# A change to a kernel

A Trainium2 kernel in raw Bass for eight cores. Each change is traced through the code before it is run; then its result is given, and at the end why.

## The inputs

From the reference program:

~~~python
D_MODEL = 1024
BATCH = 1
SEQ = 512
DEPTH = 1
CHUNK = 64
Q_BLOCK = 128
DSA_WIDTH = D_MODEL // 2
DSA_HEAD_DIM = 64
DSA_HEADS = DSA_WIDTH // DSA_HEAD_DIM
IDX_HEADS = 8
IDX_DIM = 64
TOPK_MAX = 256
HG_WIDTH = D_MODEL - DSA_WIDTH
HG_DK = 128
HG_HEADS = HG_WIDTH // HG_DK
HG_DV = HG_WIDTH // HG_HEADS
D_FF = ((8 * D_MODEL // 3 + 255) // 256) * 256
ALPHA = (2.0 * DEPTH) ** 0.25
BETA = (8.0 * DEPTH) ** -0.25
LN_EPS = 1e-5
RMS_EPS = 1e-6
SPLIT_SIZES = (DSA_WIDTH, DSA_WIDTH, DSA_WIDTH, IDX_HEADS * IDX_DIM, IDX_DIM, IDX_HEADS,
               HG_HEADS * HG_DK, HG_HEADS * HG_DK, HG_WIDTH, HG_WIDTH)
D_PROJ = sum(SPLIT_SIZES)
kernel_name = "hybrid_dsa_hgrn2_deepnorm_block"
_drawn_inputs = setup_inputs
def setup_inputs(seed: int = 0) -> dict:
    key = jax.random.key(seed)
    keys = jax.random.split(key, 16)
    f32 = jnp.float32
    x = jax.random.normal(keys[0], (BATCH, SEQ, D_MODEL), f32)
    col_scale = []
    for j, s in enumerate(SPLIT_SIZES):
        col_scale.append(jnp.full((s,), BETA if j in (2, 8) else 1.0, f32))
    col_scale = jnp.concatenate(col_scale)
    w_in = jax.random.normal(keys[1], (DEPTH, D_MODEL, D_PROJ), f32) * (D_MODEL ** -0.5) * col_scale
    w_out = jax.random.normal(keys[2], (DEPTH, D_MODEL, D_MODEL), f32) * (D_MODEL ** -0.5) * BETA
    hg_lb_logits = 0.1 * jax.random.normal(keys[3], (DEPTH + 1, HG_HEADS * HG_DK), f32)
    hg_norm_g = 1.0 + 0.02 * jax.random.normal(keys[4], (DEPTH, HG_WIDTH), f32)
    ln1_g = 1.0 + 0.02 * jax.random.normal(keys[5], (DEPTH, D_MODEL), f32)
    ln1_b = 0.02 * jax.random.normal(keys[6], (DEPTH, D_MODEL), f32)
    w_gate = jax.random.normal(keys[7], (DEPTH, D_MODEL, D_FF), f32) * (D_MODEL ** -0.5) * BETA
    w_up = jax.random.normal(keys[8], (DEPTH, D_MODEL, D_FF), f32) * (D_MODEL ** -0.5) * BETA
    w_down = jax.random.normal(keys[9], (DEPTH, D_FF, D_MODEL), f32) * (D_FF ** -0.5) * BETA
    ln2_g = 1.0 + 0.02 * jax.random.normal(keys[10], (DEPTH, D_MODEL), f32)
    ln2_b = 0.02 * jax.random.normal(keys[11], (DEPTH, D_MODEL), f32)
    return {"x": x, "w_in": w_in, "w_out": w_out, "hg_lb_logits": hg_lb_logits,
            "hg_norm_g": hg_norm_g, "ln1_g": ln1_g, "ln1_b": ln1_b, "w_gate": w_gate,
            "w_up": w_up, "w_down": w_down, "ln2_g": ln2_g, "ln2_b": ln2_b}
def setup_inputs(seed=0):
    import zlib
    import numpy as np
    out = dict(_drawn_inputs(seed))
    spreads = {}
    factors = {'hg_lb_logits': 3.249,
     'hg_norm_g': 8.0,
     'ln1_g': 2.694,
     'ln1_b': 2.732,
     'ln2_g': 2.921,
     'ln2_b': 2.83}
    for name, (base, spread) in spreads.items():
        noise = np.random.default_rng([zlib.crc32(name.encode()), seed]).standard_normal(out[name].shape)
        drawn = base * np.exp(spread * noise) if base else spread * noise
        out[name] = __import__('jax').numpy.asarray(drawn.astype(out[name].dtype))
    for name, factor in factors.items():
        out[name] = (out[name] * factor).astype(out[name].dtype)
    return out
~~~

## The kernel

This version passes the check below. Parts that the changes do not touch are left out, as marked.

~~~python
from contextlib import ExitStack
import concourse.bass as bass
from concourse import mybir
F32 = mybir.dt.float32
F32R = mybir.dt.float32r
I32 = mybir.dt.int32
ALU = mybir.AluOpType
ACT = mybir.ActivationFunctionType
CORES = 8
P = 128
SEQ, D = 512, 1024
OWN = SEQ // CORES
PRIOR = SEQ - OWN
TILES = SEQ // P
KT = D // P
HEADS, DH = 8, 64
PAIRS = HEADS // 2
TOPK = 128
HG = 4
CH = 64
PRIOR_CHUNKS = PRIOR // CH
FF = 2816
FT = FF // P
ALPHA = 2.0 ** 0.25
LN_EPS, RMS_EPS = 1e-5, 1e-6
IDX_SCALE = (64 ** -0.5) * (8 ** -0.5)
NEG = -3.0e38
TAKEN = -3.4e38
FAR = -1.0e30
LEVELS = [32, 16, 8, 4, 2, 1]
NL = len(LEVELS)
assert OWN == CH == DH
CHUNKS = [(c, min(512, FF - c)) for c in range(0, FF, 512)]
IQ, HQ, DQ, HGATE = range(4)
OWN_COLUMNS = ((1536, 2120), (0, 3656))
OUT_TILES = [4, 5, 6, 7, 0, 1, 2, 3]
FFN_TILES = [0, 1, 4, 5, 2, 3, 6, 7]
def ffn_tiles(c):
    return 2 * 512 // CHUNKS[c][1]
SLABS = ([("in", "ik", 2048, 72)]
# ... lines 41 to 49 left out
NS = len(SLABS)
NDOWN = FT // 2
SPLIT = [n for n, s in enumerate(SLABS) if s[0] in ("in", "x")]
OWN_SLABS = [n for n, s in enumerate(SLABS) if s[0] == "own"]
VALUE0 = SLABS.index(("value", 3144, 0))
OUT0 = SLABS.index(("out", 0))
DOWN0 = SLABS.index(("down", 0))
FFN_SLABS = [[n for n, s in enumerate(SLABS) if s[:2] == ("ffn", c)] for c in range(len(CHUNKS))]
RING = 11
DECAYED, LOGITS, TURNED = "decayed", "logits", "turned"
USED = list(range(NS))
FREED = [(s, None) for s in range(RING)]
# ... lines 62 to 71 left out
PLACES = RING + 8
def slot_of(n):
    return FREED[n][0]
def loaded(n):
    return 16 * sum(1 for m in range(n + 1) if slot_of(m) == slot_of(n))
UNITS = [(k, u, SLABS[n][1]) for k, n in enumerate(SPLIT) for u in range(2 if SLABS[n][3] == 256 else 1)]
OF_KIND = {kind: [j for j, v in enumerate(UNITS) if v[2] == kind] for _, _, kind in UNITS}
NU = len(UNITS)
IK_BANK, IW_BANK = 4, 5
MIX_BANK, DOWN_BANK = 5, 6
FIRST = [(0, 1), (1, 2), (2, 4), (4, 6), (6, 8)]
PIECE_OF = [i for i, (a, b) in enumerate(FIRST) for _ in range(a, b)]
X1T_BANK = (7, 4, 2, 3)
AT_BANK = [2 * (h // 4) + h % 2 for h in range(HEADS)]
AT_HALF = [(0, 1, 1, 0)[h % 4] for h in range(HEADS)]
def slab_arrays(w_in, w_out, w_gate, w_up, w_down):
    import numpy as np
    rows = {"in": w_in[0].reshape(KT, P, -1), "out": w_out[0].reshape(KT, P, -1), "gate": w_gate[0].reshape(KT, P, -1),
            "up": w_up[0].reshape(KT, P, -1), "down": w_down[0].reshape(FT, P, -1)}
    made = {"in": [], "ik": [], "out": [], "ffn": [], "down": []}
    def beside(a, b):
        return np.stack([a, b], axis=1).transpose(2, 0, 1, 3).reshape(P, -1)
    for s in SLABS:
# ... lines 95 to 114 left out
def array_of(n):
    def name(m):
        kind = SLABS[m][0]
        return "ik" if SLABS[m][1] == "ik" else "in" if kind in ("own", "value") else kind
    return name(n), sum(1 for m in range(n) if name(m) == name(n))
def build(nc, first, x_own, absent, columns, ln1_g, ln1_b, ln2_g, ln2_b, slabs, out):
    with ExitStack() as ctx:
        def sem(name):
            return ctx.enter_context(nc.semaphore(name))
        top = [16512]
        def at(name, shape, dt, offset):
            return nc.alloc_sbuf_tensor_at(name, shape, dt, offset=offset)
        def keep(name, shape, dt=F32):
            size = 4
            for s in shape[1:]:
                size *= s
            t = at(name, shape, dt, top[0])
            top[0] += (size + 31) // 32 * 32
            assert top[0] <= 229344, (name, top[0])
            return t
        ctx.enter_context(nc.sbuf_tensor("arena", [P, 52000], F32))
        ident = keep("ident", [P, P])
        level_mask = keep("level_mask", [P, NL, CH // 2], I32)
        dist = keep("dist", [P, SEQ])
        gone = keep("gone", [P, SEQ])
        neg_slope = keep("neg_slope", [P, PAIRS])
# ... lines 141 to 150 left out
        rsum = keep("rsum", [P, PAIRS])
        rinv = keep("rinv", [P, PAIRS])
        chunk_sum = keep("chunk_sum", [P, HG, PRIOR_CHUNKS])
        stats = keep("stats", [P, 2, 2, 6])
        moments = keep("moments", [P, 2, 2])
        rstd = keep("rstd", [P, 2])
        eps_ln = keep("eps_ln", [P, 1])
# ... lines 158 to 160 left out
        xT_hi = keep("xT_hi", [P, KT, SEQ], F32R)
# ... lines 162 to 174 left out
        GT = keep("GT", [P, HG, SEQ])
# ... lines 176 to 194 left out
        AT = keep("AT", [P, TILES, HG, OWN])
# ... lines 196 to 198 left out
        hgT = keep("hgT", [P, HG, OWN])
        aT = keep("aT", [P, PAIRS, OWN])
# ... lines 201 to 208 left out
        E = at("E", [P, NL, HG, OWN], F32, yT_at)
# ... lines 210 to 215 left out
        x1 = at("x1", [P, 512], F32, hq_at + 2048)
        o_n = at("o_n", [P, 2, P], F32, score_at)
        o_sq = at("o_sq", [P, 2, P], F32, score_at + 1024)
        x1n = at("x1n", [P, 512], F32, hq_at)
        x1T = at("x1T", [P, KT, OWN], F32, xo_at)
        g1, b1, g2, b2 = (at(t, [P, 512], F32, w_hi_at + 8192 + 2048 * i) for i, t in enumerate(("g1", "b1", "g2", "b2")))
        silu_n = at("silu_n", [P, 2, 512], F32, v_at)
        h_n = at("h_n", [P, 2, 512], F32, v_at + 4096)
        hT = at("hT", [P, FT, OWN], F32, kk_at)
        more = [at(f"more{i}", [P, 2048], F32, offset) for i, offset in enumerate(
            [G_at, kT_at, yT_at, bm_at] + [xT_at + 8192 * i for i in range(4)])]
        ps = ctx.enter_context(nc.psum_tensor("ps", [P, 8, 512], F32))
# ... lines 228 to 230 left out
        small_loaded, gone_loaded, res_loaded, par_loaded = (
            sem(s) for s in ("small_loaded", "gone_loaded", "res_loaded", "par_loaded"))
        hf_done, hf_out, iw_done = sem("hf_done"), sem("hf_out"), sem("iw_done")
        hi_done, lo_done, slab_used = sem("hi_done"), sem("lo_done"), sem("slab_used")
        const_step, ident_ready, consts_ready = sem("const_step"), sem("ident_ready"), sem("consts_ready")
        xT_hi_done, xT_lo_done, xo_ready = (sem(s) for s in ("xT_hi_done", "xT_lo_done", "xo_ready"))
        unit_done, unit_out = sem("unit_done"), sem("unit_out")
        own_copied, own_ps, own_out = sem("own_copied"), sem("own_ps"), sem("own_out")
# ... lines 239 to 254 left out
        hg_scaled, r_step = sem("hg_scaled"), sem("r_step")
        qk_done, masked, exp_done, rinv_done, normed = (
            sem(s) for s in ("qk_done", "masked", "exp_done", "rinv_done", "normed"))
        pT_done, pT_out, pv_done, aT_out = sem("pT_done"), sem("pT_out"), sem("pv_done"), sem("aT_out")
        res_step, ln_step, ln_norm = sem("res_step"), sem("ln_step"), sem("ln_norm")
        stats_done, stats_spread = sem("stats_done"), sem("stats_spread")
        x1T_ps, x1T_act, x1T_dve, x1_step = sem("x1T_ps"), sem("x1T_act"), sem("x1T_dve"), sem("x1_step")
        silu_done, h_done, h_ps, hT_out = (sem(s) for s in ("silu_done", "h_done", "h_ps", "hT_out"))
        last_step, stored = sem("last_step"), sem("stored")
        block = ctx.enter_context(nc.Block())
        def raw(n):
            s = slot_of(n)
            return ring[:, s, :] if s < RING else more[s - RING][:]
        def wait_slab(eng, n):
            eng.wait_ge(slab_loaded[slot_of(n)], loaded(n))
        def wait_used(eng, n):
            if n == SPLIT[0]:
                eng.wait_ge(iw_done, 1)
            elif n in SPLIT:
                eng.wait_ge(unit_done, sum(1 for k, _, _ in UNITS if SPLIT[k] <= n))
            else:
                eng.wait_ge(slab_used, sum(1 for m in range(n + 1) if m not in SPLIT))
        def ik_raw(n):
            return raw(n)[:, 0:KT * 72].rearrange("p (k c) -> p k c", c=72)[:, :, 0:DH]
        def ik_parts(w):
            v = w.rearrange("p (k c) -> p k c", c=P)
            return v[:, :, 0:DH], v[:, :, DH:P]
        def unit_bank(j):
            return IK_BANK if UNITS[j][2] == "ik" else j % 2
        def blocks(t, m):
            v = t.rearrange("p h (b t) -> p (h b) t", t=2 * m)
            return v[:, :, 0:m], v[:, :, m:2 * m]
        @block.sync
        def _(sp):
            def load(n):
                before = FREED[n][1]
                if before == DECAYED:
                    sp.wait_ge(kd_mul, 1)
                elif before == LOGITS:
                    sp.wait_ge(qk_done, 2)
                elif before == TURNED:
                    sp.wait_ge(pT_done, PAIRS)
                elif before is not None:
                    wait_used(sp, before)
                name, row = array_of(n)
                size = slabs[name].shape[2]
                sp.dma_start(raw(n)[:, 0:size], slabs[name][row]).then_inc(slab_loaded[slot_of(n)], 16)
            for i, (a, b) in enumerate(FIRST):
                sp.dma_start(first_raw[:, a:b, :], first[:, a:b, :]).then_inc(first_loaded[i], 16)
            sp.dma_start(small_t[:], columns).then_inc(small_loaded, 16)
            own_rows, parameters = ([n for n, f in enumerate(FREED[:NS]) if f[1] == e] for e in (LOGITS, VALUE0 + 1))
            for n in range(OWN_SLABS[KT // 2]):
                load(n)
            sp.dma_start(gone[0:OWN, :], absent.partition_broadcast(OWN).rearrange("p a s -> p (a s)")
                         ).then_inc(gone_loaded, 16)
            for n in range(OWN_SLABS[KT // 2], own_rows[0]):
                load(n)
            for n in range(own_rows[0], parameters[0]):
                load(n)
            sp.wait_ge(unit_done, OF_KIND["y"][3] + 1)
            sp.dma_start(x1[:], x_own).then_inc(res_loaded, 16)
            for t, v in ((g1, ln1_g), (b1, ln1_b), (g2, ln2_g), (b2, ln2_b)):
                for half in range(2):
                    sp.dma_start(t[OWN * half:OWN * (half + 1), :],
                                 v[:, 512 * half:512 * (half + 1)].partition_broadcast(OWN).rearrange("p a d -> p (a d)")
                                 ).then_inc(par_loaded, 16)
            for n in range(parameters[0], NS):
                load(n)
            sp.wait_ge(last_step, 2)
            sp.dma_start(out[:, 0:256], x1[:, 0:256]).then_inc(stored, 16)
            sp.wait_ge(stored, 32)
        @block.tensor
        def _(pe):
            mm, turn = nc.tensor.matmul, nc.tensor.transpose
            def three(o, a_hi, a_lo, b_hi, b_lo, first, end):
                mm(o, a_hi, b_hi, start=first, stop=False)
                mm(o, a_hi, b_lo, start=False, stop=False)
                return mm(o, a_lo, b_hi, start=False, stop=end)
            def keep_warm(count):
                for _ in range(count):
                    mm(ps[:, 1, 0:P], ident[:], ident[:], start=True, stop=True)
            def unit(j, tiles=range(KT)):
                k, u, kind = UNITS[j]
                s = slot_of(SPLIT[k])
                pe.wait_ge(lo_done, k + 1)
                if kind == "dk":
                    pe.wait_ge(hf_out, HG)
                if j >= 2:
                    pe.wait_ge(unit_out, j - 1)
                hi, lo = w_hi[:, k % 2, :], ring_lo[:, s, :]
                if kind == "y":
                    pe.wait_ge(A_lo_done, 1)
                    for part in range(2):
                        for i in range(TILES):
                            c = slice(i * 512 + (2 * u + part) * P, i * 512 + (2 * u + part + 1) * P)
                            last = three(ps[:, j % 2, 256 * part:256 * part + 256], hi[:, c], lo[:, c],
                                         AT_hi[:, i, :], AT_lo[:, i, :], i == 0, i == TILES - 1)
                elif kind == "ik":
                    for kt in range(KT):
                        both = ik_w[:, kt * P:(kt + 1) * P]
                        mm(ps[:, IK_BANK, :], both, xT_hi[:, kt, :], start=kt == 0, stop=False)
                        last = mm(ps[:, IK_BANK, :], both, xT_lo[:, kt, :], start=False, stop=kt == KT - 1)
                elif kind == "dv":
                    for part in range(2):
                        i = 2 * u + part
                        for kt in range(KT):
                            c = slice(kt * 256, kt * 256 + 256)
                            last = three(ps[:, j % 2, 256 * part:256 * part + 256], xT_hi[:, kt, i * P:(i + 1) * P],
                                         xT_lo[:, kt, i * P:(i + 1) * P], hi[:, c], lo[:, c], kt == 0, kt == KT - 1)
                else:
                    for kt in tiles:
                        c = slice((2 * kt + u) * P, (2 * kt + u + 1) * P)
                        last = three(ps[:, j % 2, :], hi[:, c], lo[:, c], xT_hi[:, kt, :], xT_lo[:, kt, :],
                                     kt == 0, kt == KT - 1)
                if KT - 1 in tiles:
                    last.then_inc(unit_done, 1)
# ... lines 371 to 387 left out
            def index_weights():
                wait_slab(pe, SPLIT[0])
                pe.wait_ge(xo_ready, 1)
                for kt in range(KT):
                    last = mm(ps[0:OWN, IW_BANK, 0:8], xo[:, kt, :], raw(SPLIT[0])[:, kt * 72 + DH:kt * 72 + 72],
                              start=kt == 0, stop=kt == KT - 1)
                last.then_inc(iw_done, 1)
            def beside(o_bank, n, cols, rows, first, end):
                wait_slab(pe, n)
                for kk, stationary in enumerate(rows):
                    for half in range(2):
                        last = mm(ps[OWN * half:OWN * (half + 1), o_bank, 0:cols], stationary,
                                  raw(n)[:, (2 * kk + half) * cols:(2 * kk + half + 1) * cols],
                                  start=first and kk == 0, stop=end and kk == len(rows) - 1)
                last.then_inc(slab_used, 1)
            def own_products(p, parts=range(KT // 2)):
                pe.wait_ge(xo_ready, 1)
                if p:
                    pe.wait_ge(own_copied, p)
                else:
                    pe.wait_ge(hf_out, HG)
                for i in parts:
                    beside(2, OWN_SLABS[p * KT // 2 + i], 512, [xo[:, kt, :] for kt in (2 * i, 2 * i + 1)],
                           i == 0, i == KT // 2 - 1)
            def own_turned(p):
                pe.wait_ge(own_copied, p + 1)
                if p:
                    pe.wait_ge(own_out, HQ + 1)
                for g in range(4):
                    last = turn(ps[:, 3, g * P:(g + 1) * P], own_n[:, g * P:(g + 1) * P], ident[:])
                last.then_inc(own_ps, 1)
            def four_heads(keys, h0, done):
                for h in range(h0, h0 + 4):
                    a, b = DH * (h % 2), OWN * AT_HALF[h]
                    last = mm(ps[b:b + OWN, 4 + AT_BANK[h], :], own_q[a:a + DH, h // 2, :], keys(a, h // 2),
                              start=True, stop=True)
                last.then_inc(done, 1)
            def index():
                pe.wait_ge(iq_step, 5)
                pe.wait_ge(ik_lo_done, 1)
                pe.wait_ge(iw_ready, 1)
                for g in range(PAIRS):
                    two = iq_parts[:, g, :, :]
                    mm(ps[:, 4 + g, :], two, ik_hi[:], start=True, stop=False)
                    mm(ps[:, 4 + g, :], two, ik_lo[:], start=False, stop=True).then_inc(idx_done, 1)
            def prior_scores():
                pe.wait_ge(kd_mul, 1)
                pe.wait_ge(qg_mul, 1)
                pe.wait_ge(acc_done, PAIRS)
                for i in range(TILES):
                    rows = min(P, PRIOR - P * i)
                    for h in range(HG):
                        c = 256 * (i % 2) + OWN * h
                        last = mm(ps[0:rows, 4 + i // 2, c:c + OWN], kkT[:, h, P * i:P * i + rows], qgT[:, h, :],
                                  start=True, stop=True)
                last.then_inc(prior_ps, 1)
            def levels():
# ... lines 445 to 449 left out
                for l, m in enumerate(LEVELS):
                    bank, c = (6, 256 + 128 * l) if l < 2 else (7, 128 * (l - 2))
                    for h in range(HG):
                        X = E[:, l, h, :]
# ... lines 454 to 471 left out
            def turn_values():
                pe.wait_ge(o_normed, 2)
                for g in range(2):
                    last = turn(ps[:, 6, 256 + g * P:256 + (g + 1) * P], o_n[:, g, :], ident[:])
                last.then_inc(o_turned, 1)
            def logits():
                pe.wait_ge(own_out, DQ + 1)
                pe.wait_ge(unit_out, OF_KIND["dk"][3] + 1)
                pe.wait_ge(prior_out, 1)
                pe.wait_ge(A_step, 1 + NL)
                for h0 in (0, 4):
                    four_heads(lambda a, g: kT[a:a + DH, g, :], h0, qk_done)
            def turn_p(g):
                pe.wait_ge(normed, g + 1)
                if g >= 2:
                    pe.wait_ge(pT_out, g - 1)
                for j in range(TILES):
                    last = turn(ps[:, 2 + g % 2, j * P:(j + 1) * P], probs[:, g, j * P:(j + 1) * P], ident[:])
                last.then_inc(pT_done, 1)
            def weighted_values(g):
                pe.wait_ge(pT_out, 2 * (g // 2) + 2)
                bank = 4 if g < 2 else 7
                pe.wait_ge(masked, 1 if g < 2 else PAIRS)
                pe.wait_ge(unit_out, OF_KIND["dv"][1 if g < 2 else 3] + 1)
                for j in range(TILES):
                    for h in (2 * g, 2 * g + 1):
                        b, q = OWN * (h % 2), OWN * AT_HALF[h]
                        last = mm(ps[b:b + OWN, bank, (g % 2) * OWN:(g % 2 + 1) * OWN], vN[:, j, h * DH:(h + 1) * DH],
                                  pT[:, AT_BANK[h], j, q:q + OWN], start=(j == 0), stop=(j == TILES - 1))
                last.then_inc(pv_done, 1)
            def mix(i):
                if i == 0:
                    pe.wait_ge(masked, PAIRS)
                    pe.wait_ge(r_step, 1)
                if i >= 2:
                    pe.wait_ge(aT_out, i - 1)
                beside(MIX_BANK, OUT0 + i, 512, [(hgT if i < 2 else aT)[:, kt % 4, :] for kt in OUT_TILES[2 * i:2 * i + 2]],
                       i == 0, i == KT // 2 - 1)
            pe.wait_ge(ident_ready, 1)
            keep_warm(7)
            dk, dv, y = (OF_KIND[kind] for kind in ("dk", "dv", "y"))
# ... lines 513 to 537 left out
            turn_p(3)
            weighted_values(0)
            weighted_values(1)
            unit(dv[3])
            mix(0)
            weighted_values(2)
            weighted_values(3)
# ... lines 545 to 548 left out
            for k in range(4):
                if k % 2 == 0:
                    pe.wait_ge(ln_norm, k // 2 + 1)
                turn(ps[:, X1T_BANK[k], 0:P], x1n[:, k * P:(k + 1) * P], ident[:]).then_inc(x1T_ps, 1)
            def ffn(c):
                if c >= 2:
                    pe.wait_ge(h_done, c - 1)
                n, slabs_of = ffn_tiles(c), FFN_SLABS[c]
                for i, m in enumerate(slabs_of):
                    tiles = FFN_TILES[n * i:n * i + n]
                    if c == 0:
                        pe.wait_ge(x1T_act, i + 1)
                        pe.wait_ge(x1T_dve, i + 1)
                    beside(c % 2, m, CHUNKS[c][1], [x1T[:, kt, :] for kt in tiles], i == 0, i == len(slabs_of) - 1)
            def turn_hidden(c):
                pe.wait_ge(h_done, c + 1)
                if c >= 2:
                    pe.wait_ge(hT_out, c - 1)
                for b in range(CHUNKS[c][1] // P):
                    last = turn(ps[:, 4 + c % 2, OWN * b:OWN * (b + 1)], h_n[OWN:P, c % 2, b * P:(b + 1) * P],
                                ident[OWN:P, OWN:P])
                last.then_inc(h_ps, 1)
            for c in range(len(CHUNKS)):
                ffn(c)
                if c:
                    turn_hidden(c - 1)
            for q in range(NDOWN):
                if q == 1:
                    turn_hidden(len(CHUNKS) - 1)
                pe.wait_ge(hT_out, (2 * q + 1) // 4 + 1)
                beside(DOWN_BANK, DOWN0 + q, 512, [hT[:, f, :] for f in (2 * q, 2 * q + 1)], q == 0, q == NDOWN - 1)
        @block.scalar
        def _(act):
            def cp(o, i, scale=1.0):
                return nc.scalar.activation(o, i, ACT.Copy, scale=scale)
            def split_hi(k):
                n = SPLIT[k]
                wait_slab(act, n)
                if k >= 3:
                    wait_used(act, SPLIT[k - 2])
                elif k:
                    act.wait_ge(hf_done, HG)
                if SLABS[n][1] == "ik":
                    ins = cp(ik_parts(ik_w[:])[0], ik_raw(n))
                else:
                    ins = cp(w_hi[:, k % 2, :], raw(n))
                ins.then_inc(hi_done, 1)
            for i, (a, b) in enumerate(FIRST):
                act.wait_ge(first_loaded[i], 16)
                cp(hf_hi[:, a:b, :], hf_raw[:, a:b, :]).then_inc(first_hi, 1)
                for kt in range(a, b):
                    cp(xT_hi[:, kt, :], x_raw[:, kt, :]).then_inc(xT_hi_done, 1)
            split_hi(0)
            act.wait_ge(lb_step, 2)
            nc.scalar.activation(lb_e[:], lb_e[:], ACT.Exp).then_inc(lb_exp, 1)
            def out_of(j):
                k, u, kind = UNITS[j]
                act.wait_ge(unit_done, j + 1)
                g = OF_KIND[kind].index(j)
                src = ps[:, unit_bank(j), :]
                if kind == "ik":
                    cp(ik2[0:OWN, :], src[0:OWN, :])
                    cp(half_sum[0:OWN, :], src[OWN:P, :]).then_inc(unit_out, 1)
                elif kind == "dk":
                    cp(kT[:, g, :], src).then_inc(unit_out, 1)
                elif kind == "dv":
                    c = 256 * (g // 2)
                    if g == 0:
                        act.wait_ge(mask_ready, 1)
                    cp(vN[:, 2 * u:2 * u + 2, c:c + 256], src.rearrange("p (i f) -> p i f", i=2)).then_inc(unit_out, 1)
                else:
                    cp(yT[:, 2 * g:2 * g + 2, :], src.rearrange("p (i f) -> p i f", i=2)).then_inc(unit_out, 1)
            def own_copy(p):
                wait_used(act, OWN_SLABS[(p + 1) * KT // 2 - 1])
                if p:
                    act.wait_ge(own_ps, p)
                cp(own_n[:], ps[:, 2, :]).then_inc(own_copied, 1)
            def turned_of(which):
                return ps[:, 3, :].rearrange("p (g k q) -> p g k q", k=2, q=OWN)[:, :, which % 2, :]
            def to_heads(p, scale):
                act.wait_ge(own_ps, p // 2 + 1)
                if p == DQ:
                    act.wait_ge(idx_done, PAIRS)
                cp(own_q[:], turned_of(p), scale).then_inc(own_out, 1)
            def exps(g):
                act.wait_ge(masked, g + 1)
                nc.scalar.activation(probs[:, g, :], probs[:, g, :], ACT.Exp, bias=nmax[:, g:g + 1], scale=-1.0,
                                     accum_out=rsum[:, g:g + 1]).then_inc(exp_done, 1)
            def turned_p(g):
                act.wait_ge(pT_done, g + 1)
                cp(pT[:, g, :, :].rearrange("p j q -> p (j q)"), ps[:, 2 + g % 2, :]).then_inc(pT_out, 1)
            dk, dv, y = (OF_KIND[kind] for kind in ("dk", "dv", "y"))
            for h in range(HG):
# ... lines 642 to 648 left out
            act.wait_ge(ik_ready, 2)
            cp(ik_hi[:], ik2[:]).then_inc(ik_hi_done, 1)
            split_hi(1)
            for h in range(HG):
# ... lines 653 to 656 left out
            to_heads(IQ, 1.0)
            cp(hqT[:], turned_of(HQ)).then_inc(own_out, 1)
            split_hi(2)
            out_of(dk[1])
# ... lines 661 to 690 left out
            act.wait_ge(mask_ready, 2)
            cp(gone[OWN:P, :], gone[0:OWN, :]).then_inc(mask_spread, 1)
            out_of(y[0])
            exps(0)
# ... lines 695 to 712 left out
            out_of(dv[2])
            turned_p(2)
            turned_p(3)
            out_of(dv[3])
            for part in range(2):
                act.wait_ge(pv_done, 2 * part + 2)
                cp(aT[:, 2 * part:2 * part + 2, :].rearrange("p g q -> p (g q)"), ps[:, (4, 7)[part], 0:128]
                   ).then_inc(aT_out, 1)
            def load_table(function):
                nc.scalar.activation(warm[:], eps_ln[:], function)
            def root(s):
                act.wait_ge(ln_step, 2 * s + 1)
                nc.scalar.activation(rstd[:, s:s + 1], moments[:, s, 1:2], ACT.Sqrt, bias=eps_ln[:, 0:1]
                                     ).then_inc(ln_root, 1)
            def spread_stats(s):
                act.wait_ge(stats_done, s + 1)
                cp(stats[0:OWN, s, 1, :], stats[OWN:P, s, 0, :]).then_inc(stats_spread, 1)
            load_table(ACT.Sqrt)
            spread_stats(0)
            root(0)
# ... lines 733 to 739 left out
            def silu(c):
                w = CHUNKS[c][1]
                wait_used(act, FFN_SLABS[c][-1])
                if c >= 2:
                    act.wait_ge(h_done, c - 1)
                nc.scalar.activation(silu_n[OWN:P, c % 2, 0:w], ps[0:OWN, c % 2, 0:w], ACT.Silu).then_inc(silu_done, 1)
            def hidden_out(c):
                f, nb = CHUNKS[c][0] // P, CHUNKS[c][1] // P
                act.wait_ge(h_ps, c + 1)
                cp(hT[:, f:f + nb, :].rearrange("p f q -> p (f q)"), ps[:, 4 + c % 2, 0:OWN * nb]).then_inc(hT_out, 1)
            for c in range(len(CHUNKS)):
                silu(c)
                if c:
                    hidden_out(c - 1)
            hidden_out(len(CHUNKS) - 1)
            load_table(ACT.Sqrt)
            spread_stats(1)
            root(1)
            act.wait_ge(last_step, 3)
            act.dma_start(out[:, 256:512], x1[:, 256:512]).then_inc(stored, 16)
        @block.vector
        def _(dve):
            V = nc.vector
            def split_lo(k):
                n = SPLIT[k]
                dve.wait_ge(hi_done, k + 1)
                if SLABS[n][1] == "ik":
                    hi, lo = ik_parts(ik_w[:])
                    V.tensor_tensor(lo, ik_raw(n), hi.bitcast(F32), ALU.subtract).then_inc(lo_done, 1)
                    return
                V.tensor_tensor(ring_lo[:, slot_of(n), :], raw(n), w_hi[:, k % 2, :].bitcast(F32), ALU.subtract
                                ).then_inc(lo_done, 1)
            V.memset(eps_ln[:], LN_EPS)
            V.memset(eps_rms[:], RMS_EPS)
            for h in range(HEADS):
                V.memset(neg_slope[OWN * AT_HALF[h]:OWN * AT_HALF[h] + OWN, AT_BANK[h]:AT_BANK[h] + 1], -(2.0 ** -(h + 1)))
            for i, (a, b) in enumerate(FIRST):
# ... lines 777 to 786 left out
            dve.wait_ge(lb_step, 1)
            V.tensor_tensor(lb_e[:], lb_l, lb_m[:].unsqueeze(1).broadcast_to([P, 2, HG]), ALU.subtract).then_inc(lb_step, 1)
            dve.wait_ge(lb_exp, 1)
            V.tensor_tensor(lb_m[:], lb_e[:, 0, :], lb_e[:, 1, :], ALU.add).then_inc(lb_step, 1)
            dve.wait_ge(lb_step, 3)
            V.reciprocal(lb_m[:], lb_m[:]).then_inc(lb_step, 1)
            dve.wait_ge(lb_step, 4)
            V.tensor_tensor(lb[:], lb_e[:, 0, :], lb_m[:], ALU.mult).then_inc(lb_step, 1)
            dve.wait_ge(lb_step, 5)
            V.tensor_scalar(one_lb[:], lb[:], -1.0, 1.0, ALU.mult, ALU.add).then_inc(lb_step, 1)
            dve.wait_ge(unit_out, OF_KIND["ik"][0] + 1)
            V.tensor_tensor(ik2[OWN:P, :], ik2[0:OWN, :], half_sum[0:OWN, :], ALU.add).then_inc(ik_ready, 1)
            dve.wait_ge(ik_ready, 1)
            V.tensor_tensor(ik2[0:OWN, :], ik2[0:OWN, :], half_sum[0:OWN, :], ALU.add).then_inc(ik_ready, 1)
            dve.wait_ge(ik_hi_done, 1)
            V.tensor_tensor(ik_lo[:], ik2[:], ik_hi[:].bitcast(F32), ALU.subtract).then_inc(ik_lo_done, 1)
# ... lines 803 to 862 left out
            def low_scores():
                dve.wait_ge(A_hi_done, 1)
                V.tensor_tensor(AT_lo[:], AT[:].rearrange("p i h t -> p i (h t)"), AT_hi[:].bitcast(F32), ALU.subtract
                                ).then_inc(A_lo_done, 1)
            taken = [0]
            def select_keys(count):
                for t in range(taken[0], min(taken[0] + count, TOPK // 4)):
                    dve.wait_ge(topk_step, t + 2)
                    if t % 2 == 0:
                        V.max(out=top8[0:OWN, :], in_=score[0:OWN, :]).then_inc(topk_step, 1)
                    else:
                        V.match_replace(out=score[0:OWN, :], in_to_replace=top8[0:OWN, :], in_values=score[0:OWN, :],
                                        imm_value=TAKEN).then_inc(topk_step, 1)
                taken[0] += count
# ... lines 877 to 887 left out
            dve.wait_ge(bias_ready, 1)
            V.tensor_tensor(gone[0:OWN, :], score[0:OWN, :], gone[0:OWN, :], ALU.add).then_inc(mask_ready, 1)
            dve.wait_ge(mask_spread, 1)
            for g in range(PAIRS):
                V.scalar_tensor_tensor(out=probs[:, g, :], in0=dist[:], scalar=neg_slope[:, g:g + 1], in1=gone[:],
                                       op0=ALU.mult, op1=ALU.add).then_inc(bias_ready, 1)
            split_lo(5)
            for g in range(PAIRS):
                dve.wait_ge(qk_done, g // 2 + 1)
                dve.wait_ge(bias_ready, 2 + g)
                V.tensor_tensor_reduce(out=probs[:, g, :], in0=ps[:, 4 + g, :], in1=probs[:, g, :], scale=-1.0,
                                       scalar=3.0e38, op0=ALU.add, op1=ALU.min, accum_out=nmax[:, g:g + 1]
                                       ).then_inc(masked, 1)
            for g in range(PAIRS):
                dve.wait_ge(exp_done, g + 1)
                V.reciprocal(rinv[:, g:g + 1], rsum[:, g:g + 1]).then_inc(rinv_done, 1)
                dve.wait_ge(rinv_done, g + 1)
                V.tensor_scalar(probs[:, g, :], probs[:, g, :], rinv[:, g:g + 1], None, ALU.mult).then_inc(normed, 1)
            split_lo(6)
            dve.wait_ge(rms_done, 1)
# ... lines 908 to 911 left out
            dve.wait_ge(hg_scaled, HG)
            V.tensor_tensor(hgT[:].rearrange("p h t -> p (h t)"), ps[:, 6, 256:512],
                            hgT[:].rearrange("p h t -> p (h t)"), ALU.mult).then_inc(r_step, 1)
            def residual(s):
                wait_used(dve, (OUT0 + KT // 2, NS)[s] - 1)
                V.scalar_tensor_tensor(out=x1[:], in0=x1[:], scalar=ALPHA, in1=ps[:, (MIX_BANK, DOWN_BANK)[s], :],
                                       op0=ALU.mult, op1=ALU.add).then_inc(res_step, 1)
                dve.wait_ge(res_step, s + 1)
                V.bn_stats(out=stats[:, s, 0, :], in_=x1[:]).then_inc(stats_done, 1)
                dve.wait_ge(stats_done, s + 1)
                V.tensor_copy(stats[OWN:P, s, 1, :], stats[0:OWN, s, 0, :]).then_inc(stats_spread, 1)
                dve.wait_ge(stats_spread, 2 * s + 2)
                V.bn_aggr(out=moments[:, s, :], in_=stats[:, s, :, :]).then_inc(ln_step, 1)
            def scale_of(s):
                dve.wait_ge(ln_root, s + 1)
                V.reciprocal(rstd[:, s:s + 1], rstd[:, s:s + 1]).then_inc(ln_step, 1)
                dve.wait_ge(ln_step, 2 * s + 2)
            dve.wait_ge(res_loaded, 16)
            residual(0)
            scale_of(0)
            for half in range(2):
                cols = slice(256 * half, 256 * (half + 1))
                V.tensor_scalar(x1n[:, cols], x1[:, cols], moments[:, 0, 0:1], rstd[:, 0:1], ALU.subtract, ALU.mult
                                ).then_inc(ln_norm, 1)
            for k in (1, 3):
                dve.wait_ge(x1T_ps, k + 1)
                for half in range(2):
                    kt = k + 4 * half
                    V.tensor_scalar(x1T[:, kt, :], ps[:, X1T_BANK[k], OWN * half:OWN * (half + 1)], g1_t[:, kt:kt + 1],
                                    b1_t[:, kt:kt + 1], ALU.mult, ALU.add).then_inc(x1T_dve, 1)
            for c in range(len(CHUNKS)):
                w = CHUNKS[c][1]
                dve.wait_ge(silu_done, c + 1)
                if c >= 2:
                    dve.wait_ge(h_ps, c - 1)
                V.tensor_tensor(h_n[OWN:P, c % 2, 0:w], ps[OWN:P, c % 2, 0:w], silu_n[OWN:P, c % 2, 0:w], ALU.mult
                                ).then_inc(h_done, 1)
            dve.wait_ge(x1_step, 2)
            residual(1)
            dve.wait_ge(par_loaded, 128)
            dve.wait_ge(ln_step, 3)
            V.scalar_tensor_tensor(out=x1[:], in0=x1[:], scalar=moments[:, 1, 0:1], in1=g2[:], op0=ALU.subtract,
                                   op1=ALU.mult).then_inc(last_step, 1)
            scale_of(1)
            dve.wait_ge(last_step, 1)
            for half in range(2):
                cols = slice(256 * half, 256 * (half + 1))
                V.scalar_tensor_tensor(out=x1[:, cols], in0=x1[:, cols], scalar=rstd[:, 1:2], in1=b2[:, cols],
                                       op0=ALU.mult, op1=ALU.add).then_inc(last_step, 1)
        @block.gpsimd
        def _(pool):
            g = nc.gpsimd
            n = [0]
            def then(ins):
                n[0] += 1
                ins.then_inc(const_step, 1)
                pool.wait_ge(const_step, n[0])
            then(g.memset(ident[:], 0.0))
            g.affine_select(out=ident[:], in_=ident[:], compare_op=ALU.not_equal, fill=1.0, base=0,
                            pattern=[[-1, P]], channel_multiplier=1).then_inc(ident_ready, 1)
            g.memset(AT[:], 0.0)
            then(g.memset(keep_state[:], 1.0))
# ... lines 974 to 1032 left out
def kernel(x, w_in, w_out, hg_lb_logits, hg_norm_g, ln1_g, ln1_b, w_gate, w_up, w_down, ln2_g, ln2_b):
# ... lines 1034 to 1039 left out
    rows = dict(in_ln1_g=ln1_g, in_ln1_b=ln1_b, in_ln2_g=ln2_g, in_ln2_b=ln2_b)
    shared.update((k, np.ascontiguousarray(v)) for k, v in rows.items())
# ... lines 1042 to 1054 left out
    given = {k: nc.dram_tensor(k, v.shape, mybir.dt.from_np(v.dtype), kind="ExternalInput").ap()
             for k, v in cores[0].items()}
    out = nc.dram_tensor("out_y", (P, 512), F32, kind="ExternalOutput").ap()
# ... lines 1058 to 1062 left out
~~~

## The check

Each version is built for the chip and then run in the instruction-level simulator with its race detector on. The run must end, and the outputs must be finite and agree with the reference within bounds. A version can fail by a data race, a semaphore race, a deadlock, NaN or inf, wrong values, a read of memory that it has not written, or a refusal by the build. The simulator fills memory that was never written with NaN and refuses most reads of bytes that still belong to an earlier tile.

## Change 1, to the kernel above

~~~diff
--- before.py
+++ after.py
@@ -78,7 +78,7 @@
 OF_KIND = {kind: [j for j, v in enumerate(UNITS) if v[2] == kind] for _, _, kind in UNITS}
 NU = len(UNITS)
 IK_BANK, IW_BANK = 4, 5
-MIX_BANK, DOWN_BANK = 5, 6
+SUM_BANK = (5, 6)
 FIRST = [(0, 1), (1, 2), (2, 4), (4, 6), (6, 8)]
 PIECE_OF = [i for i, (a, b) in enumerate(FIRST) for _ in range(a, b)]
 X1T_BANK = (7, 4, 2, 3)
@@ -151,7 +151,7 @@
         rsum = keep("rsum", [P, PAIRS])
         rinv = keep("rinv", [P, PAIRS])
         chunk_sum = keep("chunk_sum", [P, HG, PRIOR_CHUNKS])
-        stats = keep("stats", [P, 2, 2, 6])
+        stats = keep("stats", [P, 2, 4, 6])
         moments = keep("moments", [P, 2, 2])
         rstd = keep("rstd", [P, 2])
         eps_ln = keep("eps_ln", [P, 1])
@@ -256,7 +256,7 @@
         qk_done, masked, exp_done, rinv_done, normed = (
             sem(s) for s in ("qk_done", "masked", "exp_done", "rinv_done", "normed"))
         pT_done, pT_out, pv_done, aT_out = sem("pT_done"), sem("pT_out"), sem("pv_done"), sem("aT_out")
-        res_step, ln_step, ln_norm = sem("res_step"), sem("ln_step"), sem("ln_norm")
+        sums_open, seeded, sum_half, ln_step, ln_norm = (sem(s) for s in ("sums_open", "seeded", "sum_half", "ln_step", "ln_norm"))
         stats_done, stats_spread = sem("stats_done"), sem("stats_spread")
         x1T_ps, x1T_act, x1T_dve, x1_step = sem("x1T_ps"), sem("x1T_act"), sem("x1T_dve"), sem("x1_step")
         silu_done, h_done, h_ps, hT_out = (sem(s) for s in ("silu_done", "h_done", "h_ps", "hT_out"))
@@ -320,7 +320,7 @@
                                  ).then_inc(par_loaded, 16)
             for n in range(parameters[0], NS):
                 load(n)
-            sp.wait_ge(last_step, 2)
+            sp.wait_ge(last_step, 3)
             sp.dma_start(out[:, 0:256], x1[:, 0:256]).then_inc(stored, 16)
             sp.wait_ge(stored, 32)
         @block.tensor
@@ -499,14 +499,34 @@
                         last = mm(ps[b:b + OWN, bank, (g % 2) * OWN:(g % 2 + 1) * OWN], vN[:, j, h * DH:(h + 1) * DH],
                                   pT[:, AT_BANK[h], j, q:q + OWN], start=(j == 0), stop=(j == TILES - 1))
                 last.then_inc(pv_done, 1)
+            def open_sums(s):
+                if s:
+                    pe.wait_ge(ln_norm, 2)
+                else:
+                    pe.wait_ge(masked, PAIRS)
+                    pe.wait_ge(r_step, 1)
+                for part in range(2):
+                    mm(ps[:, SUM_BANK[part], 0:256], xT_hi[:, 0, 0:P], xT_hi[:, 0, 0:256], start=True, stop=False
+                       ).then_inc(sums_open, 1)
+            def sums(n, rows, end):
+                wait_slab(pe, n)
+                for part in range(2):
+                    for kk, stationary in enumerate(rows):
+                        for half in range(2):
+                            a = (2 * kk + half) * 512 + 256 * part
+                            last = mm(ps[OWN * half:OWN * (half + 1), SUM_BANK[part], 0:256], stationary, raw(n)[:, a:a + 256],
+                                      start=False, stop=end and kk == len(rows) - 1)
+                    if end and part == 0:
+                        last.then_inc(sum_half, 1)
+                last.then_inc(slab_used, 1)
             def mix(i):
                 if i == 0:
+                    pe.wait_ge(seeded, 1)
                     pe.wait_ge(masked, PAIRS)
                     pe.wait_ge(r_step, 1)
                 if i >= 2:
                     pe.wait_ge(aT_out, i - 1)
-                beside(MIX_BANK, OUT0 + i, 512, [(hgT if i < 2 else aT)[:, kt % 4, :] for kt in OUT_TILES[2 * i:2 * i + 2]],
-                       i == 0, i == KT // 2 - 1)
+                sums(OUT0 + i, [(hgT if i < 2 else aT)[:, kt % 4, :] for kt in OUT_TILES[2 * i:2 * i + 2]], i == KT // 2 - 1)
             pe.wait_ge(ident_ready, 1)
             keep_warm(7)
             dk, dv, y = (OF_KIND[kind] for kind in ("dk", "dv", "y"))
@@ -538,6 +558,7 @@
             turn_p(3)
             weighted_values(0)
             weighted_values(1)
+            open_sums(0)
             unit(dv[3])
             mix(0)
             weighted_values(2)
@@ -572,11 +593,15 @@
                 ffn(c)
                 if c:
                     turn_hidden(c - 1)
+                else:
+                    open_sums(1)
             for q in range(NDOWN):
+                if q == 0:
+                    pe.wait_ge(seeded, 2)
                 if q == 1:
                     turn_hidden(len(CHUNKS) - 1)
                 pe.wait_ge(hT_out, (2 * q + 1) // 4 + 1)
-                beside(DOWN_BANK, DOWN0 + q, 512, [hT[:, f, :] for f in (2 * q, 2 * q + 1)], q == 0, q == NDOWN - 1)
+                sums(DOWN0 + q, [hT[:, f, :] for f in (2 * q, 2 * q + 1)], q == NDOWN - 1)
         @block.scalar
         def _(act):
             def cp(o, i, scale=1.0):
@@ -630,6 +655,15 @@
                 if p == DQ:
                     act.wait_ge(idx_done, PAIRS)
                 cp(own_q[:], turned_of(p), scale).then_inc(own_out, 1)
+            def seed(s):
+                act.wait_ge(sums_open, 2 * s + 2)
+                if s:
+                    act.wait_ge(x1_step, 2)
+                else:
+                    act.wait_ge(res_loaded, 16)
+                for part in range(2):
+                    last = cp(ps[:, SUM_BANK[part], 0:256], x1[:, 256 * part:256 * (part + 1)], ALPHA)
+                last.then_inc(seeded, 1)
             def exps(g):
                 act.wait_ge(masked, g + 1)
                 nc.scalar.activation(probs[:, g, :], probs[:, g, :], ACT.Exp, bias=nmax[:, g:g + 1], scale=-1.0,
@@ -713,6 +747,7 @@
             out_of(dv[2])
             turned_p(2)
             turned_p(3)
+            seed(0)
             out_of(dv[3])
             for part in range(2):
                 act.wait_ge(pv_done, 2 * part + 2)
@@ -725,8 +760,8 @@
                 nc.scalar.activation(rstd[:, s:s + 1], moments[:, s, 1:2], ACT.Sqrt, bias=eps_ln[:, 0:1]
                                      ).then_inc(ln_root, 1)
             def spread_stats(s):
-                act.wait_ge(stats_done, s + 1)
-                cp(stats[0:OWN, s, 1, :], stats[OWN:P, s, 0, :]).then_inc(stats_spread, 1)
+                act.wait_ge(stats_done, 2 * s + 2)
+                cp(stats[0:OWN, s, 2:4, :], stats[OWN:P, s, 0:2, :]).then_inc(stats_spread, 1)
             load_table(ACT.Sqrt)
             spread_stats(0)
             root(0)
@@ -751,11 +786,13 @@
                 silu(c)
                 if c:
                     hidden_out(c - 1)
+                if c == 1:
+                    seed(1)
             hidden_out(len(CHUNKS) - 1)
             load_table(ACT.Sqrt)
             spread_stats(1)
             root(1)
-            act.wait_ge(last_step, 3)
+            act.wait_ge(last_step, 4)
             act.dma_start(out[:, 256:512], x1[:, 256:512]).then_inc(stored, 16)
         @block.vector
         def _(dve):
@@ -912,26 +949,26 @@
             dve.wait_ge(hg_scaled, HG)
             V.tensor_tensor(hgT[:].rearrange("p h t -> p (h t)"), ps[:, 6, 256:512],
                             hgT[:].rearrange("p h t -> p (h t)"), ALU.mult).then_inc(r_step, 1)
-            def residual(s):
-                wait_used(dve, (OUT0 + KT // 2, NS)[s] - 1)
-                V.scalar_tensor_tensor(out=x1[:], in0=x1[:], scalar=ALPHA, in1=ps[:, (MIX_BANK, DOWN_BANK)[s], :],
-                                       op0=ALU.mult, op1=ALU.add).then_inc(res_step, 1)
-                dve.wait_ge(res_step, s + 1)
-                V.bn_stats(out=stats[:, s, 0, :], in_=x1[:]).then_inc(stats_done, 1)
-                dve.wait_ge(stats_done, s + 1)
-                V.tensor_copy(stats[OWN:P, s, 1, :], stats[0:OWN, s, 0, :]).then_inc(stats_spread, 1)
+            def moments_of(s):
+                for half in range(2):
+                    if half:
+                        wait_used(dve, (OUT0 + KT // 2, NS)[s] - 1)
+                    else:
+                        dve.wait_ge(sum_half, s + 1)
+                    V.bn_stats(out=stats[:, s, half, :], in_=ps[:, SUM_BANK[half], 0:256]).then_inc(stats_done, 1)
+                dve.wait_ge(stats_done, 2 * s + 2)
+                V.tensor_copy(stats[OWN:P, s, 2:4, :], stats[0:OWN, s, 0:2, :]).then_inc(stats_spread, 1)
                 dve.wait_ge(stats_spread, 2 * s + 2)
                 V.bn_aggr(out=moments[:, s, :], in_=stats[:, s, :, :]).then_inc(ln_step, 1)
             def scale_of(s):
                 dve.wait_ge(ln_root, s + 1)
                 V.reciprocal(rstd[:, s:s + 1], rstd[:, s:s + 1]).then_inc(ln_step, 1)
                 dve.wait_ge(ln_step, 2 * s + 2)
-            dve.wait_ge(res_loaded, 16)
-            residual(0)
+            moments_of(0)
             scale_of(0)
             for half in range(2):
                 cols = slice(256 * half, 256 * (half + 1))
-                V.tensor_scalar(x1n[:, cols], x1[:, cols], moments[:, 0, 0:1], rstd[:, 0:1], ALU.subtract, ALU.mult
+                V.tensor_scalar(x1n[:, cols], ps[:, SUM_BANK[half], 0:256], moments[:, 0, 0:1], rstd[:, 0:1], ALU.subtract, ALU.mult
                                 ).then_inc(ln_norm, 1)
             for k in (1, 3):
                 dve.wait_ge(x1T_ps, k + 1)
@@ -946,14 +983,15 @@
                     dve.wait_ge(h_ps, c - 1)
                 V.tensor_tensor(h_n[OWN:P, c % 2, 0:w], ps[OWN:P, c % 2, 0:w], silu_n[OWN:P, c % 2, 0:w], ALU.mult
                                 ).then_inc(h_done, 1)
-            dve.wait_ge(x1_step, 2)
-            residual(1)
+            moments_of(1)
             dve.wait_ge(par_loaded, 128)
             dve.wait_ge(ln_step, 3)
-            V.scalar_tensor_tensor(out=x1[:], in0=x1[:], scalar=moments[:, 1, 0:1], in1=g2[:], op0=ALU.subtract,
-                                   op1=ALU.mult).then_inc(last_step, 1)
+            for half in range(2):
+                cols = slice(256 * half, 256 * (half + 1))
+                V.scalar_tensor_tensor(out=x1[:, cols], in0=ps[:, SUM_BANK[half], 0:256], scalar=moments[:, 1, 0:1],
+                                       in1=g2[:, cols], op0=ALU.subtract, op1=ALU.mult).then_inc(last_step, 1)
             scale_of(1)
-            dve.wait_ge(last_step, 1)
+            dve.wait_ge(last_step, 2)
             for half in range(2):
                 cols = slice(256 * half, 256 * (half + 1))
                 V.scalar_tensor_tensor(out=x1[:, cols], in0=x1[:, cols], scalar=rstd[:, 1:2], in1=b2[:, cols],
~~~

### Trace

1. Hunks in the diff's order.
- `MIX_BANK, DOWN_BANK` become `SUM_BANK = (5, 6)`. Both sums now use columns 0:256 of both banks.
- `stats` grows from 2 to 4 groups of 6 per stage, 96 bytes more in all.
- `res_step` goes; `sums_open`, `seeded` and `sum_half` arrive.
- SP waits for `last_step` 3 instead of 2.
- PE gains `open_sums` and `sums`, and `mix` waits for `seeded` 1. `open_sums(0)` sits before `unit(dv[3])`, `open_sums(1)` after `ffn(0)`. The down loop waits for `seeded` 2 at q=0.
- ACT gains `seed`: stage 0 after `turned_p(3)`, stage 1 at c=1 of the FFN loop. `spread_stats` copies two groups, and ACT's final wait is 4.
- DVE: `residual` becomes `moments_of`, reading PSUM. `x1n` and the last normalisation read PSUM, and two half-width writes of `x1` replace one.

2. Does seeding from ACT survive the matmuls? `open_sums` writes `ps[:, SUM_BANK[part], 0:256]` with `start=True` and M=128, N=256. The Trainium skill's PSUM page says that this sets the written bits of those columns in all four quadrants, and that ScalarE writes leave bits alone. A later `start=False` matmul then adds to the seed. The page's warning that only a zero seed is safe concerns bits of unknown state, and here they are set on purpose. The seed is fp32 and starts at byte 0 of a bank, so it is legal. The scheme holds as long as nothing else touches those banks before the sum ends.

3. Stage 0, banks 5 and 6. Logits used banks 4 to 7, and `masked` >= 4 covers DVE's reads of them. Bank 6 columns 256:512 held the turned values; `r_step` >= 1 follows their read by the hgT multiply. `open_sums(0)` waits for both. Until `mix(3)` the printed PE work uses `unit(dv[3])` in bank 0 or 1 and `weighted_values(2)`, `(3)` in bank 7. No printed write enters 5 or 6. This stage closes on the printed lines; lines 545 to 548 are left out.

4. Can stage 0 block? ACT's `seed(0)` waits for `sums_open` 2 and `res_loaded` 16. PE reaches `open_sums(0)` after `weighted_values(1)`, needing `pT_out` 2 and dv[1] out, both earlier on ACT. `r_step` comes from DVE work that `mix(0)` already required. The x_own DMA waits for `unit_done` of y[3], an earlier unit. `unit(dv[3])` does not depend on `seed(0)`. No cycle appears.

5. Half handoff. `sum_half` is attached to the last part-0 matmul of the final slab. DVE then reads bank 5 while PE writes bank 6: different banks. Matmuls complete in program order, so the increment covers all earlier part-0 products. `slab_used` follows part 1, and the DVE read of bank 6 waits for it. `stats_done` reaches 2 in stage 0 and 4 in stage 1, matching `2 * s + 2`. `stats_spread` is still two per stage. Every group of `stats[:, s, 0:4, :]` is written before `bn_aggr` on both halves of the partitions.

6. End of the kernel. `last_step` reaches 1, 2 in the first pair of halves, then 3 and 4. SP waits for 3 and stores the first half; ACT waits for 4. The pair reads PSUM in0 and SBUF in1, one PSUM tensor input, which is legal. DVE's removed wait `x1_step` 2 now sits in `seed(1)`, and reaches DVE through `seeded`, the sums and `sum_half`. These counts close.

7. Stage 1: who else writes banks 5 and 6 once `open_sums(1)` has run? `ffn` uses banks 0 and 1. The unchanged `turn_hidden(c)` writes `ps[:, 4 + c % 2, OWN * b:OWN * (b + 1)]`. There are six chunks, c=0..5, five of 512 and one of 256. For c=1 it is bank 5, columns 0:64, 64:128, 128:192 and 192:256, exactly the seeded region. Before the change the down sum was in bank 6 only, so bank 5 was free for this. Now `SUM_BANK[0]` is 5.

8. Order of `seed(1)` against `turn_hidden(1)`. ACT: `silu(0)`, `silu(1)`, `hidden_out(0)`, `seed(1)`, `silu(2)`, `hidden_out(1)`. PE: `ffn(0)`, `open_sums(1)`, `ffn(1)`, `turn_hidden(0)`, `ffn(2)`, `turn_hidden(1)`. `turn_hidden(1)` waits for `h_done` 2, which follows `silu(1)`, earlier than the seed on ACT. `ffn(2)` waits only for `h_done` 1 and its slabs. The `hT_out` wait needs c >= 2. PE's only wait for `seeded` 2 is at q=0, far later. In the other direction, `seed(1)` waits for `sums_open` 4 and `x1_step` 2, and `hidden_out(0)` for `h_ps` 1; none covers `turn_hidden(1)`. ACT's write and PE's write of bank 5 columns 0:256 are therefore unordered: a data race, and a possible PSUM bank collision.

9. Further accesses to bank 5. At q=0 PE waits for `seeded` 2 and `hT_out` (1 // 4 + 1) = 1; the latest earlier wait, in `turn_hidden(4)`, is `hT_out` 3, covering chunks 0 to 2. ACT's `hidden_out(3)` reads bank 5 with nothing ordering it before the first down product written there. `turn_hidden(5)` at q=1 overwrites columns 0:128 after q=0 has added to them, and `hidden_out(5)` reads them. Even on a benign schedule the first half loses its residual, since turns 1 and 3 overwrite the seed. Wrong values are certain if the run is allowed to reach the output.

10. The operand of `open_sums(1)`, `xT_hi[:, 0, 0:256]`: `more` reuses `xT_at + 8192 * i` for slabs, and `open_sums(1)` has no slab wait. The definition of `xT_at` and the `FREED` entries are left out, so an overlap with a DMA load is possible but not settled.

11. Weighing. Stage 0, the counts and operand legality close. The unchanged odd-chunk turns share bank 5 with the new down sum. The missing order between `seed(1)` and `turn_hidden(1)` exists on every schedule and is met during the FFN, before any output comparison. Wrong values would follow at the end. The race detector should speak first, so a data race is forecast.

Verdict before the run: it fails with a data race (chance of passing: 3 in 100).

### Result

The version failed with a data race.

~~~text
RaceCondition: Single-core race (core 0)
READ(xT_hi_71) without proper synchronization with prior op WRITE(more4_126) that updates slab_loaded15 to 16, but this READ only waited on slab_loaded15 >= 0. The prior op is SDMA packets on HWDGE queue of SP (qSPDynamicHW) engines 0,1,2,3,4,5,6,7,8,9,10,11,12,13,14,15 (#48 on engine 0).
Prior Instruction I-204 :  SP DMACopy wait:S[unit_done]>=13 out=[dt.float32@more4_126_set:[[2048, 128], [1, 2048]]] in=[dt.float32@in_w_ffn_set+2883584:[[2048, 128], [1, 2048]]] queue=qSPDynamicHW mode=Copy oob_is_err=True cce_op=AluOpType.bypass single_packet=False ant_dge_precooked=True  update:S[slab_loaded15]+=16
Current Instruction I-1159 :  PE Matmult wait:S[ln_norm]>=2 out=[dt.float32@ps_set+2560:[[4096, 128], [1, 256]]] in=[dt.float32r@xT_hi_71_set:[[4096, 128], [1, 256]], dt.float32r@xT_hi_71_set:[[4096, 128], [1, 128]]] start_tensor_calc=True stop_tensor_calc=False tile_size=(128, 128) tile_position=(0, 0)  update:S[sums_open]++1
~~~

## Trying a fix

Step 10 found it: I-1159, `open_sums(1)` writing bank 5 (`ps_set+2560`), reads `xT_hi_71` while I-204 loads `more4_126` there, with `slab_loaded15` unwaited. The opener needs a surviving operand: `ident` and `hgT`. Steps 7 to 9 name the bank 5 clash; odd turns move to bank 7.

~~~diff
--- before.py
+++ after.py
@@ -507,5 +507,5 @@
                     pe.wait_ge(r_step, 1)
                 for part in range(2):
-                    mm(ps[:, SUM_BANK[part], 0:256], xT_hi[:, 0, 0:P], xT_hi[:, 0, 0:256], start=True, stop=False
+                    mm(ps[:, SUM_BANK[part], 0:256], ident[:], hgT[:].rearrange("p h t -> p (h t)"), start=True, stop=False
                        ).then_inc(sums_open, 1)
             def sums(n, rows, end):
@@ -587,5 +587,5 @@
                     pe.wait_ge(hT_out, c - 1)
                 for b in range(CHUNKS[c][1] // P):
-                    last = turn(ps[:, 4 + c % 2, OWN * b:OWN * (b + 1)], h_n[OWN:P, c % 2, b * P:(b + 1) * P],
+                    last = turn(ps[:, 4 + 3 * (c % 2), OWN * b:OWN * (b + 1)], h_n[OWN:P, c % 2, b * P:(b + 1) * P],
                                 ident[OWN:P, OWN:P])
                 last.then_inc(h_ps, 1)
@@ -782,5 +782,5 @@
                 f, nb = CHUNKS[c][0] // P, CHUNKS[c][1] // P
                 act.wait_ge(h_ps, c + 1)
-                cp(hT[:, f:f + nb, :].rearrange("p f q -> p (f q)"), ps[:, 4 + c % 2, 0:OWN * nb]).then_inc(hT_out, 1)
+                cp(hT[:, f:f + nb, :].rearrange("p f q -> p (f q)"), ps[:, 4 + 3 * (c % 2), 0:OWN * nb]).then_inc(hT_out, 1)
             for c in range(len(CHUNKS)):
                 silu(c)
~~~

`r_step` 1 orders the write of `hgT` before both openers, and its 4 by 64 values fill 256 columns. Bank 7 is free in the FFN: `ffn(0)` waits for `x1T_act` 4 and `x1T_dve` 4. No count or space total changes. The remaining risks are a left-out reuse of `hgT` and the simulator's handling of a ScalarE seed inside an open sum, which this run first reaches. Chance of passing: 82 in 100.

The patched version passed the check.

The run confirms the three edits together; no run tested the operand or the bank move alone, and the patched version was not run on a chip. The patch cures both faults. By the printed lines, banks 2 and 3 would also serve the turns. That no left-out line reuses `hgT` is unread. "which this run first reaches" is false of stage 0: `mix(0)` follows `seeded` 1, before `open_sums(1)`. That `ffn(0)` waits up to 4 assumes four chunk-0 slabs, whose list is left out.

## Why change 1 failed

The deciding rule comes from the message: a read must be ordered with the DMA into its bytes, even where the product is thrown away.

Stage 0 was safe: `open_sums(0)` precedes `unit(dv[3])` on PE, the load waits for all thirteen units, and matmuls complete in program order, by the Trainium skill's TensorE page. Before the change the printed code has no PE read of `xT_hi` as late as the FFN.

For this pair only the checker objects. By the code, `seed` waits for both openings and overwrites every opened value; by the PSUM page the matmul sets the bits and ScalarE leaves them.

The second fault's rule is that two engines that access one bank in the same quadrants, to read or to write, need an order between them. The old down sum kept out of the turns' banks. Left in, the bank 5 fault would harm a chip (not run).

The trace in hindsight. The verdict came by another cause: step 8's unordered `seed(1)` and `turn_hidden(1)` in bank 5. The message names the pair that step 10 raised and left as "possible but not settled", and settles that doubt. Step 10 rested on the left-out `xT_at` and `FREED`. Step 11 ranked the bank 5 fault first, but I-1159 issues right after `ffn(0)`, before `turn_hidden(1)`. The bank 5 faults of steps 7 to 9 stand by the code; no run reported them. The patched version lacks them, since `4 + 3 * (c % 2)` gives banks 4 and 7 to both the turns and `hidden_out`.

To carry over. When a new instruction borrows an old buffer as a dummy operand, list every buffer placed over those bytes and check that its load is ordered with the read, even if the product is thrown away. When a sum takes over another PSUM bank, list the unchanged writers and readers of that bank.
